# Mixer-phase interleaving rework: two generator lanes, inline convolution input, and changed buffer ownership for column sums and evacuation tiles

A Trainium2 kernel in Tile, reviewed for correctness before it was run.

## The reference

~~~python
import jax, jax.numpy as jnp
from jax import lax
import numpy as np
D_MODEL = 2048
BATCH = 1
SEQ = 256
DEPTH = 2
MIX_WIDTH = D_MODEL
N_MIXERS = 4
GROUP_WIDTH = MIX_WIDTH // N_MIXERS
GMLP_CHUNK = 128
GMLP_GROUPS = 8
GMLP_GROUP_DIM = GROUP_WIDTH // GMLP_GROUPS
DIFF_HEAD_DIM = 64
DIFF_HEADS = GROUP_WIDTH // (2 * DIFF_HEAD_DIM)
ATTN_BLOCK = 128
DIL_HEAD_DIM = 64
DIL_HEADS = GROUP_WIDTH // DIL_HEAD_DIM
DIL_PATTERNS = ((128, 1), (512, 4), (2048, 16))
CONV_WIDTH = 31
CONV_CH = GROUP_WIDTH
D_FF = 4 * D_MODEL
N_IN_SPLITS = 10
IN_WIDTH = N_IN_SPLITS * GROUP_WIDTH
N_ALIBI_HEADS = DIFF_HEADS + DIL_HEADS
NORM_EPS = 1e-6
kernel_name = "hybrid_parallel_gmlp_diffattn_dilated_conformer"
def rmsnorm(x, g):
    xf = x.astype(jnp.float32)
    y = xf * lax.rsqrt(jnp.mean(xf * xf, axis=-1, keepdims=True) + NORM_EPS)
    return (y * g.astype(jnp.float32)).astype(x.dtype)
def layernorm_noparam(x):
    xf = x.astype(jnp.float32)
    mu = jnp.mean(xf, axis=-1, keepdims=True)
    xc = xf - mu
    y = xc * lax.rsqrt(jnp.mean(xc * xc, axis=-1, keepdims=True) + NORM_EPS)
    return y.astype(x.dtype)
def alibi_slopes():
    i = jnp.arange(1, N_ALIBI_HEADS + 1, dtype=jnp.float32)
    s = 2.0 ** (-8.0 * i / N_ALIBI_HEADS)
    diff_idx = np.arange(0, N_ALIBI_HEADS, 3)
    dil_idx = np.array([j for j in range(N_ALIBI_HEADS) if j % 3 != 0])
    return s[diff_idx], s[dil_idx]
def gmlp_mixer(u, v, w_s, b_s):
    B, S, _ = u.shape
    u = jax.nn.gelu(u)
    v = layernorm_noparam(jax.nn.gelu(v))
    nc = S // GMLP_CHUNK
    vc = v.reshape(B, nc, GMLP_CHUNK, GMLP_GROUPS, GMLP_GROUP_DIM)
    causal = jnp.tril(jnp.ones((GMLP_CHUNK, GMLP_CHUNK), dtype=bool))
    w = jnp.where(causal[None], w_s, jnp.zeros_like(w_s))
    z = jnp.einsum('gts,bcsgd->bctgd', w, vc) + b_s.T[None, None, :, :, None]
    return u * z.reshape(B, S, GROUP_WIDTH)
def diff_attention(q, k, v, lam, lam_init, subln_g, slopes):
    B, S = q.shape[:2]
    nb = S // ATTN_BLOCK
    scale = DIFF_HEAD_DIM ** -0.5
    key_pos = jnp.arange(S)
    qb = q.reshape(B, nb, ATTN_BLOCK, DIFF_HEADS, 2, DIFF_HEAD_DIM).transpose(1, 0, 2, 3, 4, 5)
    def block(args):
        qi, start = args
        s = jnp.einsum('bqhcd,bkhcd->bhcqk', qi, k).astype(jnp.float32) * scale
        dist = (start + jnp.arange(ATTN_BLOCK))[:, None] - key_pos[None, :]
        bias = -slopes[:, None, None, None] * dist.astype(jnp.float32)
        s = jnp.where(dist >= 0, s + bias, -jnp.inf)
        p = jax.nn.softmax(s, axis=-1)
        a = p[:, :, 0] - lam * p[:, :, 1]
        return jnp.einsum('bhqk,bkhe->bqhe', a.astype(v.dtype), v)
    o = lax.map(block, (qb, jnp.arange(nb) * ATTN_BLOCK))
    o = o.transpose(1, 0, 2, 3, 4).reshape(B, S, DIFF_HEADS, 2 * DIFF_HEAD_DIM)
    o = rmsnorm(o, subln_g) * (1.0 - lam_init)
    return o.reshape(B, S, GROUP_WIDTH)
def dilated_attention(q, k, v, slopes):
    B, S, H, dh = q.shape
    scale = dh ** -0.5
    results = []
    for window, dil in DIL_PATTERNS:
        n = window // dil
        seg = n * dil
        sp = -(-S // seg) * seg
        nb = sp // seg
        def to_classes(t):
            t = jnp.pad(t, ((0, 0), (0, sp - S), (0, 0), (0, 0)))
            t = t.reshape(B, sp // dil, dil, H, dh).transpose(0, 2, 3, 1, 4)
            return t.reshape(B, dil, H, nb, n, dh)
        def with_prev(t):
            prev = jnp.pad(t, ((0, 0), (0, 0), (0, 0), (1, 0), (0, 0), (0, 0)))[:, :, :, :-1]
            return jnp.concatenate([prev, t], axis=4)
        def from_classes(t):
            e = t.shape[-1]
            t = t.reshape(B, dil, H, sp // dil, e).transpose(0, 3, 1, 2, 4).reshape(B, sp, H, e)
            return t[:, :S]
        qc = to_classes(q)
        kb = with_prev(to_classes(k))
        vb = with_prev(to_classes(v))
        s = jnp.einsum('brhcqd,brhckd->brhcqk', qc, kb).astype(jnp.float32) * scale
        step = n + jnp.arange(n)[:, None] - jnp.arange(2 * n)[None, :]
        has_key = (jnp.arange(nb)[:, None, None] > 0) | (jnp.arange(2 * n)[None, None, :] >= n)
        valid = (step >= 0) & (step <= n) & has_key
        bias = -slopes[:, None, None, None] * (step * dil).astype(jnp.float32)
        s = jnp.where(valid, s + bias, -jnp.inf)
        m = jnp.max(s, axis=-1, keepdims=True)
        p = jnp.exp(s - m)
        l = jnp.sum(p, axis=-1, keepdims=True)
        o = jnp.einsum('brhcqk,brhckd->brhcqd', p.astype(v.dtype), vb).astype(jnp.float32)
        results.append((from_classes(m), from_classes(l), from_classes(o)))
    m_all = results[0][0]
    for m_i, _, _ in results[1:]:
        m_all = jnp.maximum(m_all, m_i)
    num = sum(jnp.exp(m_i - m_all) * o_i for m_i, _, o_i in results)
    den = sum(jnp.exp(m_i - m_all) * l_i for m_i, l_i, _ in results)
    return (num / den).astype(q.dtype).reshape(B, S, GROUP_WIDTH)
def conformer_conv(a, gate, w_dw, b_dw, norm_g):
    h = a * jax.nn.sigmoid(gate)
    h = lax.conv_general_dilated(
        h, w_dw[:, None, :].astype(h.dtype), window_strides=(1,), padding=[(CONV_WIDTH - 1, 0)],
        dimension_numbers=('NWC', 'WIO', 'NWC'), feature_group_count=CONV_CH)
    h = rmsnorm(h + b_dw, norm_g)
    return jax.nn.silu(h)
def setup_inputs(seed: int = 0) -> dict:
    key = jax.random.key(seed)
    ks = jax.random.split(key, 20)
    L, f32 = DEPTH, jnp.float32
    nrm = lambda k, shape, scale: jax.random.normal(k, shape, f32) * scale
    gain = lambda k, shape: 1.0 + 0.1 * jax.random.normal(k, shape, f32)
    return {
        "x": jax.random.normal(ks[0], (BATCH, SEQ, D_MODEL), f32),
        "g_mix_pre": gain(ks[1], (L, D_MODEL)),
        "g_mix_post": gain(ks[2], (L, D_MODEL)),
        "w_in": nrm(ks[3], (L, D_MODEL, IN_WIDTH), D_MODEL ** -0.5),
        "gmlp_w": nrm(ks[4], (L, GMLP_GROUPS, GMLP_CHUNK, GMLP_CHUNK), GMLP_CHUNK ** -0.5),
        "gmlp_b": gain(ks[5], (L, GMLP_GROUPS, GMLP_CHUNK)),
        "diff_lam": nrm(ks[6], (L, 4, DIFF_HEAD_DIM), 0.1),
        "diff_subln": gain(ks[7], (L, 2 * DIFF_HEAD_DIM)),
        "conv_w": nrm(ks[8], (L, CONV_WIDTH, CONV_CH), CONV_WIDTH ** -0.5),
        "conv_b": nrm(ks[9], (L, CONV_CH), 0.02),
        "conv_norm": gain(ks[10], (L, CONV_CH)),
        "w_out": nrm(ks[11], (L, MIX_WIDTH, D_MODEL), MIX_WIDTH ** -0.5),
        "g_ffn_pre": gain(ks[12], (L, D_MODEL)),
        "g_ffn_post": gain(ks[13], (L, D_MODEL)),
        "w_ff1": nrm(ks[14], (L, D_MODEL, D_FF), D_MODEL ** -0.5),
        "w_ff2": nrm(ks[15], (L, D_FF, D_MODEL), D_FF ** -0.5),
    }
def reference(x, g_mix_pre, g_mix_post, w_in, gmlp_w, gmlp_b, diff_lam, diff_subln,
              conv_w, conv_b, conv_norm, w_out, g_ffn_pre, g_ffn_post, w_ff1, w_ff2):
    B, S, _ = x.shape
    slopes_diff, slopes_dil = alibi_slopes()
    for li in range(DEPTH):
        h = rmsnorm(x, g_mix_pre[li])
        proj = jnp.einsum('bsd,de->bse', h, w_in[li])
        a_u, a_v, b_q, b_k, b_v, c_q, c_k, c_v, d_a, d_g = jnp.split(proj, N_IN_SPLITS, axis=-1)
        out_a = gmlp_mixer(a_u, a_v, gmlp_w[li], gmlp_b[li])
        lam_init = 0.8 - 0.6 * float(np.exp(-0.3 * li))
        lp = diff_lam[li].astype(jnp.float32)
        lam = jnp.exp(jnp.sum(lp[0] * lp[1])) - jnp.exp(jnp.sum(lp[2] * lp[3])) + lam_init
        out_b = diff_attention(
            b_q.reshape(B, S, DIFF_HEADS, 2, DIFF_HEAD_DIM),
            b_k.reshape(B, S, DIFF_HEADS, 2, DIFF_HEAD_DIM),
            b_v.reshape(B, S, DIFF_HEADS, 2 * DIFF_HEAD_DIM),
            lam, lam_init, diff_subln[li], slopes_diff)
        out_c = dilated_attention(
            c_q.reshape(B, S, DIL_HEADS, DIL_HEAD_DIM),
            c_k.reshape(B, S, DIL_HEADS, DIL_HEAD_DIM),
            c_v.reshape(B, S, DIL_HEADS, DIL_HEAD_DIM),
            slopes_dil)
        out_d = conformer_conv(d_a, d_g, conv_w[li], conv_b[li], conv_norm[li])
        mixed = jnp.concatenate([out_a, out_b, out_c, out_d], axis=-1)
        x = x + rmsnorm(jnp.einsum('bse,ed->bsd', mixed, w_out[li]), g_mix_post[li])
        h = rmsnorm(x, g_ffn_pre[li])
        f = jnp.square(jax.nn.relu(jnp.einsum('bsd,df->bsf', h, w_ff1[li])))
        x = x + rmsnorm(jnp.einsum('bsf,fd->bsd', f, w_ff2[li]), g_ffn_post[li])
    return x
_drawn_inputs = setup_inputs
def setup_inputs(seed=0):
    import zlib
    import numpy as np
    out = dict(_drawn_inputs(seed))
    spreads = {}
    factors = {'conv_b': 2.862}
    for name, (base, spread) in spreads.items():
        noise = np.random.default_rng([zlib.crc32(name.encode()), seed]).standard_normal(out[name].shape)
        drawn = base * np.exp(spread * noise) if base else spread * noise
        out[name] = __import__('jax').numpy.asarray(drawn.astype(out[name].dtype))
    for name, factor in factors.items():
        out[name] = (out[name] * factor).astype(out[name].dtype)
    return out
~~~

## The kernel before

This version deadlocked:

~~~text
DeadlockException: Deadlock detected!
Tile ch_921 (needed by I-922, InstMemset from kernel.py::242) is waiting for a slot of tag 'ch' (without tag= or offset=, a tile's tag is its name) of pool 'mx0' (bufs=2); all of that tag's slots are held by ch_480, ch_720.
Tile dag_640 (needed by I-643, InstTensorTensor from kernel.py::186) is waiting for a slot of tag 'dag' (without tag= or offset=, a tile's tag is its name) of pool 'mx0' (bufs=4); all of that tag's slots are held by dag_432, dag_436, dag_524, dag_582.
Tile w22_726 (needed by I-727, InstDMACopy from kernel.py::104) is waiting for a slot of tag 'w' of pool 'wpool' (bufs=3); all of that tag's slots are held by w19_636, w20_668, w21_694.
If the tiles on a line above must be live at the same time, raise bufs= for their tag or give some of them another tag.
  line 576, in kernel: with tile.TileContext(nc) as tc:
~~~

~~~python
import math
from contextlib import ExitStack
import numpy as np
import concourse.bass as bass
import concourse.tile as tile
from concourse import mybir
from concourse.masks import make_identity
from concourse._compat import with_exitstack
F32 = mybir.dt.float32
F32R = mybir.dt.float32r
AF = mybir.ActivationFunctionType
ALU = mybir.AluOpType
AX = mybir.AxisListType
PSUM = bass.MemoryType.PSUM
P = 128
L = 2
D = 2048
T = 256
GW = 512
FF = 8192
KD = D // P
EPS = 1e-6
TAPS = 31
PAD = TAPS - 1
HALF = 8
N_HEADS_ALL = 12
MASKED = 3.0e38
W_BUFS, H_BUFS, G4 = 3, 6, 4
SLOPES = 2.0 ** (-8.0 * np.arange(1, N_HEADS_ALL + 1) / N_HEADS_ALL)
DIFF_SLOPES = [float(SLOPES[j]) for j in range(0, N_HEADS_ALL, 3)]
DIL_SLOPES = [float(SLOPES[j]) for j in range(N_HEADS_ALL) if j % 3 != 0]
SCALE = 64 ** -0.5
LAM_INIT = [0.8 - 0.6 * float(np.exp(-0.3 * li)) for li in range(L)]
A_U, A_V, B_Q, B_K, B_V, C_Q, C_K, C_V, D_A, D_G = range(10)
IN_ORDER = []
for i in range(4):
    IN_ORDER += [("c", D_A, i), ("c", D_G, i)]
IN_ORDER += [("t", C_V, 0)]
for i in range(4):
    IN_ORDER += [("c", C_Q, i), ("c", C_K, i)]
IN_ORDER += [("t", B_V, 0)]
for i in range(4):
    IN_ORDER += [("c", B_Q, i), ("c", B_K, i)]
IN_ORDER += [("t", A_V, 0)]
IN_ORDER += [("c", A_U, i) for i in range(4)]
OUT_GROUPS = (3, 2, 1, 0)
PG_MIX_PRE, PG_MIX_POST, PG_FFN_PRE, PG_FFN_POST = 0, 16, 32, 48
P_CONV_B, P_CONV_N, P_SUBLN, P_CONV_W = 64, 68, 72, 73
NPAR = P_CONV_W + 4 * TAPS
@with_exitstack
def trunk_kernel(ctx, tc, xT, wu, par, gw, gb, lam, dist, mult, out):
    nc = tc.nc
    ctx.enter_context(tc.manual_schedule())
    const = ctx.enter_context(tc.tile_pool(name="const", bufs=1))
    big = ctx.enter_context(tc.tile_pool(name="big", bufs=1))
    wpool = ctx.enter_context(tc.tile_pool(name="wpool", bufs=W_BUFS))
    hpool = ctx.enter_context(tc.tile_pool(name="hpool", bufs=H_BUFS))
    ev = ctx.enter_context(tc.tile_pool(name="ev", bufs=2))
    st = ctx.enter_context(tc.tile_pool(name="st", bufs=1))
    tiny = ctx.enter_context(tc.tile_pool(name="tiny", bufs=2))
    pacc = ctx.enter_context(tc.tile_pool(name="pacc", bufs=4, space=PSUM))
    psc = ctx.enter_context(tc.tile_pool(name="psc", bufs=2, space=PSUM))
    ptr = ctx.enter_context(tc.tile_pool(name="ptr", bufs=1, space=PSUM))
    po = ctx.enter_context(tc.tile_pool(name="po", bufs=1, space=PSUM))
    V, S, G, PE = nc.vector, nc.scalar, nc.gpsimd, nc.tensor
    X = big.tile([P, KD, T], F32, name="X")
    for q in range(4):
        nc.sync.dma_start(X[:, 4 * q : 4 * q + 4, :], xT[:, 4 * q : 4 * q + 4, :])
    prm = const.tile([P, L, NPAR], F32, name="prm")
    G.dma_start(prm, par)
    dist_sb = const.tile([P, 3, P], F32, name="dist_sb")
    G.dma_start(dist_sb, dist)
    mult_sb = const.tile([P, 3, P], F32, name="mult_sb")
    G.dma_start(mult_sb, mult)
    ones = const.tile([P, P], F32, name="ones")
    G.memset(ones, 1.0)
    epst = const.tile([P, 1], F32, name="epst")
    G.memset(epst, EPS)
    ident = const.tile([P, P], F32, name="ident")
    make_identity(nc, ident)
    def par_ap(li, c):
        return prm[:, li, c : c + 1]
    lamv = const.tile([P, L], F32, name="lamv")
    with tc.tile_pool(name="lam", bufs=1) as lpool:
        lamt = lpool.tile([P, L, 4, 64], F32, name="lamt")
        G.dma_start(lamt.rearrange("p l a d -> p (l a d)"), lam.rearrange("l a d -> (l a d)").partition_broadcast(P))
        lp = lpool.tile([P, L, 2, 64], F32, name="lp")
        V.tensor_tensor(lp, lamt[:, :, 0:4:2, :], lamt[:, :, 1:4:2, :], ALU.mult)
        ls = lpool.tile([P, L, 2], F32, name="ls")
        V.reduce_sum(ls, lp, axis=AX.X)
        le = lpool.tile([P, L, 2], F32, name="le")
        S.activation(le, ls, AF.Exp)
        for li in range(L):
            V.scalar_tensor_tensor(lamv[:, li : li + 1], le[:, li, 0:1], LAM_INIT[li], le[:, li, 1:2], ALU.add, ALU.subtract)
    subg = const.tile([P, L], F32, name="subg")
    for li in range(L):
        V.tensor_scalar(subg[:, li : li + 1], par_ap(li, P_SUBLN), 1.0 - LAM_INIT[li], None, ALU.mult)
    n_units = wu.shape[0]
    wt, wh, wl = {}, {}, {}
    state = {"dma": 0, "split": 0}
    def load_one():
        u = state["dma"]
        t = wpool.tile([P, HALF * P], F32, tag="w", name=f"w{u}")
        nc.sync.dma_start(t, wu[u])
        wt[u] = t
        state["dma"] += 1
    def split_to(i):
        while state["split"] <= min(i, n_units - 1):
            u = state["split"]
            while state["dma"] <= u:
                load_one()
            t = wt.pop(u)
            h = hpool.tile([P, HALF * P], F32R, tag="h", name=f"h{u}")
            l = hpool.tile([P, HALF * P], F32R, tag="l", name=f"l{u}")
            S.activation(h, t, AF.Copy)
            V.tensor_tensor(l, t, h.bitcast(F32), ALU.subtract)
            wh[u], wl[u] = h, l
            state["split"] += 1
            if state["dma"] < min(u + 1 + W_BUFS, n_units):
                load_one()
    unit = [0]
    gens = []
    def pump():
        for g in list(gens):
            try:
                next(g)
            except StopIteration:
                gens.remove(g)
    def mm_c(ps, u, k, rhs, kk):
        w = slice(k * P, (k + 1) * P)
        PE.matmul(ps, wh[u][:, w], rhs[:, kk, :], start=kk == 0, stop=False)
        PE.matmul(ps[:, T:], wl[u][:, w], rhs[:, kk, 0:T], start=False, stop=kk == KD - 1)
    def done(u):
        wh.pop(u)
        wl.pop(u)
    def unit_c(rhs):
        ps = pacc.tile([P, 2 * T], F32, tag="acc", name=f"acc{unit[0]}")
        for half in range(2):
            u = unit[0]
            unit[0] += 1
            split_to(u)
            for k in range(HALF):
                if k == HALF // 2:
                    pump()
                kk = half * HALF + k
                mm_c(ps, u, k, rhs, kk)
            done(u)
            split_to(u + H_BUFS - 1)
            pump()
        return ps
    def group_c(rhs):
        pss = [pacc.tile([P, 2 * T], F32, tag="acc", name=f"accg{unit[0]}_{j}") for j in range(4)]
        for q in range(4):
            u = unit[0]
            unit[0] += 2
            split_to(u + 1)
            for k in range(4):
                for j in range(4):
                    mm_c(pss[j], u + j // 2, (j % 2) * 4 + k, rhs, 4 * q + k)
            done(u)
            done(u + 1)
            split_to(u + H_BUFS)
        return pss
    def unit_t(xhl):
        pss = [pacc.tile([P, GW], F32, tag="acc", name=f"acct{unit[0]}_{t}") for t in range(2)]
        for e in range(8):
            u = unit[0]
            unit[0] += 1
            split_to(u)
            for k in range(2):
                kk = 2 * e + k
                w = slice(k * GW, (k + 1) * GW)
                for t in range(2):
                    h = xhl[:, kk, t * P : (t + 1) * P]
                    l = xhl[:, kk, T + t * P : T + (t + 1) * P]
                    PE.matmul(pss[t], h, wh[u][:, w], start=kk == 0, stop=False)
                    PE.matmul(pss[t], h, wl[u][:, w], start=False, stop=False)
                    PE.matmul(pss[t], l, wh[u][:, w], start=False, stop=kk == KD - 1)
                pump()
            done(u)
            split_to(u + H_BUFS - 1)
        return pss
    def evac(ps, u):
        r = ev.tile([P, T], F32, tag="evr", name="evr")
        S.activation(r, ps[:, T:], AF.Copy)
        V.tensor_tensor(u, ps[:, 0:T], r, ALU.add)
        return u
    def etile(tag, bufs=2):
        return ev.tile([P, T], F32, tag=tag, name=tag, bufs=bufs)
    def rsqrt(ss, n, shape, tag):
        pool, tmp = (st, "big") if shape[1] == T else (tiny, tag)
        a = pool.tile(shape, F32, tag=tmp + "a", name=tag + "a")
        V.tensor_scalar(a, ss, 1.0 / n, EPS, ALU.mult, ALU.add)
        s = pool.tile(shape, F32, tag=tmp + "s", name=tag + "s")
        S.activation(s, ss, AF.Sqrt, bias=epst, scale=1.0 / n)
        r0 = pool.tile(shape, F32, tag=tmp + "r", name=tag + "r0")
        V.reciprocal(r0, s)
        V.tensor_tensor(a, a, r0, ALU.mult)
        V.scalar_tensor_tensor(a, a, -0.5, r0, ALU.mult, ALU.mult)
        r = pool.tile(shape, F32, tag=tag, name=tag)
        V.scalar_tensor_tensor(r, a, 1.5, r0, ALU.add, ALU.mult)
        return r
    def col_sum(ss):
        ps = po.tile([P, T], F32, tag="o", name="colsum")
        PE.matmul(ps, ones, ss, start=True, stop=True)
        return ps
    def hi_lo(dst, kk, src, scale=1.0):
        h = dst[:, kk, 0:T]
        S.activation(h, src, AF.Copy, scale=scale)
        if isinstance(scale, float):
            V.tensor_tensor(dst[:, kk, T:], src, h.bitcast(F32), ALU.subtract)
        else:
            V.scalar_tensor_tensor(dst[:, kk, T:], src, scale, h.bitcast(F32), ALU.mult, ALU.subtract)
    def residual(rb, yg, xhl, li, gcol, first=False):
        for k in range(KD):
            xk = X[:, k, :]
            if not first:
                V.tensor_tensor(yg[:, k, :], yg[:, k, :], rb, ALU.mult)
                V.tensor_tensor(xk, xk, yg[:, k, :], ALU.add)
            hi_lo(xhl, k, xk, par_ap(li, gcol + k))
    def add_square(ss, x, first):
        if first:
            S.activation(ss, x, AF.Square)
        else:
            sq = etile("sq")
            S.activation(sq, x, AF.Square)
            V.tensor_tensor(ss, ss, sq, ALU.add)
    def x_stats():
        ss = st.tile([P, T], F32, tag="ss", name="ssx")
        for k in range(KD):
            add_square(ss, X[:, k, :], k == 0)
        return ss
    def y_out(ps, m, yg, ss, li, gcol, add):
        y = evac(ps, etile("u", 4))
        if add:
            V.tensor_tensor(y, y, yg[:, m, :], ALU.add)
        add_square(ss, y, m == 0)
        S.activation(yg[:, m, :], y, AF.Copy, scale=par_ap(li, gcol + m))
    def conv_gen(li, i, a, g, acc):
        S.activation(g, g, AF.Sigmoid)
        h = mx.tile([P, PAD + T], F32, tag="ch", name="ch")
        G.memset(h[:, 0:PAD], 0.0)
        yield
        V.tensor_tensor(h[:, PAD:], a, g, ALU.mult)
        yield
        w = lambda j: par_ap(li, P_CONV_W + i * TAPS + j)
        V.tensor_scalar(acc, h[:, 0:T], w(0), par_ap(li, P_CONV_B + i), ALU.mult, ALU.add)
        for j in range(1, TAPS):
            V.scalar_tensor_tensor(acc, h[:, j : j + T], w(j), acc, ALU.mult, ALU.add)
            if j % 2 == 0:
                yield
    def conv_all(li, parts, mhl):
        acc = mx.tile([P, 4, T], F32, tag="g4", name="cacc", bufs=G4)
        for i in range(4):
            while i not in parts:
                yield
            yield from conv_gen(li, i, *parts[i], acc[:, i, :])
        ss = mx.tile([P, T], F32, tag="css", name="css", bufs=1)
        for i in range(4):
            add_square(ss, acc[:, i, :], i == 0)
            yield
        ps = col_sum(ss)
        yield
        rb = rsqrt(ps, GW, [P, T], "crb")
        yield
        for i in range(4):
            hn = acc[:, i, :]
            V.tensor_tensor(hn, hn, rb, ALU.mult)
            so = mx.tile([P, T], F32, tag="ot", name="cso")
            S.activation(so, hn, AF.Silu, scale=par_ap(li, P_CONV_N + i))
            yield
            hi_lo(mhl, i, so)
            yield
    def scores(q, k, slopes):
        s2 = mx.tile([P, 2, 3, P], F32, tag="s2", name="s2", bufs=3)
        pss = []
        for j in range(2):
            r = slice(64 * j, 64 * j + 64)
            ps = psc.tile([P, 3 * P], F32, tag="sc", name="sc")
            PE.matmul(ps[:, 0:P], q[r, 0:P], k[r, 0:P], start=True, stop=True)
            PE.matmul(ps[:, P:], q[r, P:T], k[r, 0:T], start=True, stop=True)
            pss.append(ps)
        yield
        for j in range(2):
            V.scalar_tensor_tensor(
                s2[:, j].rearrange("p a b -> p (a b)"), pss[j], SCALE / slopes[j],
                dist_sb.rearrange("p a b -> p (a b)"), ALU.mult, ALU.subtract)
        yield
        m = tiny.tile([P, 2, 2], F32, tag="m", name="m")
        V.reduce_max(m[:, :, 0], s2[:, :, 0, :], axis=AX.X)
        V.reduce_max(m[:, :, 1], s2[:, :, 1:3, :], axis=AX.XY)
        nm = tiny.tile([P, 2, 2], F32, tag="nm", name="nm")
        for j in range(2):
            V.tensor_scalar(nm[:, j], m[:, j], -slopes[j], None, ALU.mult)
        yield
        return s2, nm
    BLK = (slice(0, 1), slice(1, 3))
    def transposed(p):
        ps = ptr.tile([P, 3, P], F32, tag="tr", name="tr")
        for b in range(3):
            PE.transpose(ps[:, b, :], p[:, b, :], ident)
        yield
        pt = mx.tile([P, 3, P], F32, tag="pt", name="pt", bufs=2)
        S.activation(pt, ps, AF.Copy)
        yield
        return pt
    def values(o, c0, pt, v, w):
        PE.matmul(o[:, 0, c0], pt[:, 0, :], v[:, 0, w], start=True, stop=True)
        PE.matmul(o[:, 1, c0], pt[:, 1, :], v[:, 0, w], start=True, stop=False)
        PE.matmul(o[:, 1, c0], pt[:, 2, :], v[:, 1, w], start=False, stop=True)
    def dil_gen(li, pr, q, k, v, mhl):
        slopes = DIL_SLOPES[2 * pr : 2 * pr + 2]
        s2, nm = yield from scores(q, k, slopes)
        p = mx.tile([P, 2, 3, P], F32, tag="s2", name="p2", bufs=3)
        for j in range(2):
            for b in range(2):
                S.activation(p[:, j, BLK[b]], s2[:, j, BLK[b]], AF.Exp, bias=nm[:, j, b : b + 1], scale=slopes[j])
        yield
        l = tiny.tile([P, 2, 2], F32, tag="l", name="l")
        pm = mx.tile([P, 2, 3, P], F32, tag="s2", name="pm", bufs=3)
        for j in range(2):
            for b in range(2):
                V.scalar_tensor_tensor(pm[:, j, BLK[b]], p[:, j, BLK[b]], 1.0, mult_sb[:, BLK[b]], ALU.mult, ALU.mult, accum_out=l[:, j, b : b + 1])
        rl = tiny.tile([P, 2, 2], F32, tag="rl", name="rl")
        V.reciprocal(rl, l)
        yield
        o = None
        for j in range(2):
            pt = yield from transposed(pm[:, j])
            if o is None:
                o = po.tile([P, 2, P], F32, tag="o", name="od")
            h = 2 * pr + j
            values(o, slice(64 * j, 64 * j + 64), pt, v, slice(64 * h, 64 * h + 64))
        yield
        on = mx.tile([P, 2, P], F32, tag="on", name="on")
        V.tensor_tensor(
            on.rearrange("p b (j d) -> p b j d", j=2), o.rearrange("p b (j d) -> p b j d", j=2),
            rl.rearrange("p j b -> p b j").unsqueeze(3).to_broadcast([P, 2, 2, 64]), ALU.mult)
        yield
        ps = ptr.tile([P, T], F32, tag="tr", name="trd")
        for b in range(2):
            PE.transpose(ps[:, b * P : (b + 1) * P], on[:, b, :], ident)
        yield
        ot = mx.tile([P, T], F32, tag="ot", name="ot")
        V.tensor_copy(ot, ps)
        yield
        hi_lo(mhl, 4 + pr, ot)
        yield
    def diff_gen(li, h, q, k, v, mhl):
        slopes = [DIFF_SLOPES[h]] * 2
        s2, nm = yield from scores(q, k, slopes)
        p = mx.tile([P, 2, 3, P], F32, tag="s2", name="p2", bufs=3)
        l = tiny.tile([P, 2, 2], F32, tag="l", name="l")
        for j in range(2):
            for b in range(2):
                S.activation(p[:, j, BLK[b]], s2[:, j, BLK[b]], AF.Exp, bias=nm[:, j, b : b + 1], scale=slopes[j], accum_out=l[:, j, b : b + 1])
        yield
        rl = tiny.tile([P, 2, 2], F32, tag="rl", name="rl")
        V.reciprocal(rl, l)
        r1 = tiny.tile([P, 2], F32, tag="r1", name="r1")
        V.tensor_scalar(r1, rl[:, 1], lamv[:, li : li + 1], None, ALU.mult)
        both = mx.tile([P, 2, 3, P], F32, tag="s2", name="a2", bufs=3)
        a, tmp = both[:, 0], both[:, 1]
        for b in range(2):
            V.tensor_scalar(tmp[:, BLK[b]], p[:, 1, BLK[b]], r1[:, b : b + 1], None, ALU.mult)
        for b in range(2):
            V.scalar_tensor_tensor(a[:, BLK[b]], p[:, 0, BLK[b]], rl[:, 0, b : b + 1], tmp[:, BLK[b]], ALU.mult, ALU.subtract)
        yield
        pt = yield from transposed(a)
        o = po.tile([P, 2, P], F32, tag="o", name="ob")
        values(o, slice(0, P), pt, v, slice(h * P, (h + 1) * P))
        yield
        ss = tiny.tile([P, 2], F32, tag="oss", name="oss")
        junk = mx.tile([P, 2, P], F32, tag="on", name="junk")
        for b in range(2):
            S.activation(junk[:, b, :], o[:, b, :], AF.Square, accum_out=ss[:, b : b + 1])
        yield
        rs = rsqrt(ss, P, [P, 2], "ors")
        on = mx.tile([P, 2, P], F32, tag="on", name="onb")
        for b in range(2):
            V.tensor_scalar(on[:, b, :], o[:, b, :], rs[:, b : b + 1], None, ALU.mult)
        yield
        ps = ptr.tile([P, T], F32, tag="tr", name="trb")
        for b in range(2):
            PE.transpose(ps[:, b * P : (b + 1) * P], on[:, b, :], ident)
        yield
        ot = mx.tile([P, T], F32, tag="ot", name="ot")
        V.tensor_copy(ot, ps)
        yield
        hi_lo(mhl, 8 + h, ot, subg[:, li : li + 1])
        yield
    def gate_gen(li, vg, wT, bb, zs):
        vn = mx.tile([P, 2, GW], F32, tag="g4", name="vn", bufs=G4)
        for c in range(2):
            s6 = tiny.tile([P, 6], F32, tag="s6", name="s6")
            V.bn_stats(s6, vg[:, c, :])
            mv = tiny.tile([P, 2], F32, tag="mv", name="mv")
            V.bn_aggr(mv, s6)
            yield
            rs = rsqrt(mv[:, 1:2], 1, [P, 1], "vrs")
            V.tensor_scalar(vn[:, c, :], vg[:, c, :], mv[:, 0:1], rs, ALU.subtract, ALU.mult)
            yield
        zb = mx.tile([P, 4, 2, P], F32, tag="g4", name="zb", bufs=G4)
        for i in range(4):
            z = po.tile([P, 2, P], F32, tag="o", name="z")
            for c in range(2):
                for j in range(2):
                    g = 2 * i + j
                    PE.matmul(z[64 * j : 64 * j + 64, c, :], vn[:, c, 64 * g : 64 * g + 64], wT[:, g, :], start=True, stop=True)
            yield
            V.tensor_tensor(zb[:, i], z, bb[:, i, :].unsqueeze(1).to_broadcast([P, 2, P]), ALU.add)
            zs.append(zb[:, i])
            yield
    ffn = None
    for li in range(L):
        xhl = big.tile([P, KD, 2 * T], F32R, tag="xhl", name=f"xhl{li}")
        if li == 0:
            residual(None, None, xhl, li, PG_MIX_PRE, first=True)
        else:
            residual(rb, yg, xhl, li, PG_MIX_PRE)
            ffn.close()
        ss = x_stats()
        mix = ExitStack()
        mx = mix.enter_context(tc.tile_pool(name=f"mx{li}", bufs=2, reuse_waits="tile"))
        mhl = big.tile([P, KD, 2 * T], F32R, tag="mhl", name=f"mhl{li}")
        parts, chans, vtok, zs = {}, {}, {}, []
        gens.append(conv_all(li, parts, mhl))
        def mtile(tag, bufs):
            return mx.tile([P, T], F32, tag=tag, name=tag, bufs=bufs)
        us = [evac(ps, mtile("dag", 4)) for ps in group_c(xhl)]
        rbx = rsqrt(col_sum(ss), D, [P, T], "rbx")
        pt_ = po.tile([P, 2], F32, tag="o", name="sst")
        for t in range(2):
            PE.matmul(pt_[:, t : t + 1], ss[:, t * P : (t + 1) * P], ones[:, 0:1], start=True, stop=True)
        rtok = rsqrt(pt_, D, [P, 2], "rtok")
        for n, (kind, grp, i) in enumerate(IN_ORDER):
            if kind == "t":
                pss = unit_t(xhl)
                vs = mx.tile([P, 2, GW], F32, tag="g4", name="vt", bufs=G4)
                for t in range(2):
                    S.activation(vs[:, t, :], pss[t], AF.Gelu_apprx_tanh if grp == A_V else AF.Copy, scale=rtok[:, t : t + 1])
                vtok[grp] = vs
                if grp == A_V:
                    wT = mx.tile([P, 8, P], F32, tag="g4", name="wT", bufs=G4)
                    G.dma_start(wT, gw[li])
                    G.affine_select(wT, wT, pattern=[[0, 8], [1, P]], compare_op=ALU.is_ge, fill=0.0, base=0, channel_multiplier=-1)
                    bb = mx.tile([P, 4, P], F32, tag="bb", name="bb", bufs=1)
                    for g in range(8):
                        G.dma_start(bb[64 * (g % 2) : 64 * (g % 2) + 64, g // 2, :], gb[li, g].partition_broadcast(64))
                    gens.append(gate_gen(li, vs, wT, bb, zs))
                continue
            c = us[n] if n < 4 else evac(unit_c(xhl), mtile("dag" if grp in (D_A, D_G) else "qk", 4))
            V.tensor_tensor(c, c, rbx, ALU.mult)
            chans[grp, i] = c
            if grp == D_G:
                parts[i] = (chans[D_A, i], c)
            elif grp == C_K:
                gens.append(dil_gen(li, i, chans[C_Q, i], c, vtok[C_V], mhl))
            elif grp == B_K:
                gens.append(diff_gen(li, i, chans[B_Q, i], c, vtok[B_V], mhl))
            elif grp == A_U:
                while len(zs) <= i:
                    pump()
                S.activation(c, c, AF.Gelu_apprx_tanh)
                oa = mtile("ot", 2)
                V.tensor_tensor(oa, c, zs[i].rearrange("p c t -> p (c t)"), ALU.mult)
                hi_lo(mhl, 12 + i, oa)
        while gens:
            pump()
        mix.close()
        ffn = ExitStack()
        fp = ffn.enter_context(tc.tile_pool(name=f"fp{li}", bufs=1, reuse_waits="tile"))
        yg = fp.tile([P, KD, T], F32, tag="yg", name=f"yg{li}")
        ss = st.tile([P, T], F32, tag="ss", name="ssy")
        for m in range(KD):
            y_out(unit_c(mhl), m, yg, ss, li, PG_MIX_POST, False)
        rb = rsqrt(col_sum(ss), D, [P, T], "rb")
        xhl = big.tile([P, KD, 2 * T], F32R, tag="xhl", name=f"fhl{li}")
        residual(rb, yg, xhl, li, PG_FFN_PRE)
        ssx = x_stats()
        yg = fp.tile([P, KD, T], F32, tag="yg", name=f"yf{li}")
        for blk in range(4):
            fhl = big.tile([P, KD, 2 * T], F32R, tag="mhl", name=f"f{li}_{blk}")
            def ff_out(u, j):
                V.tensor_tensor(u, u, rbx, ALU.mult)
                f = fp.tile([P, T], F32, tag="f", name="f", bufs=2)
                V.scalar_tensor_tensor(f, u, 0.0, u, ALU.max, ALU.mult)
                hi_lo(fhl, j, f)
            us = []
            if blk == 0:
                us = [evac(ps, etile("u", 4)) for ps in group_c(xhl)]
                rbx = rsqrt(col_sum(ssx), D, [P, T], "rbx")
            for j in range(KD):
                ff_out(us[j] if j < len(us) else evac(unit_c(xhl), etile("u", 4)), j)
            if blk == 3:
                ss = st.tile([P, T], F32, tag="ss", name="ssf")
            for m in range(KD):
                ps = unit_c(fhl)
                if blk == 3:
                    y_out(ps, m, yg, ss, li, PG_FFN_POST, True)
                elif blk == 0:
                    evac(ps, yg[:, m, :])
                else:
                    y = evac(ps, etile("u", 4))
                    V.tensor_tensor(yg[:, m, :], yg[:, m, :], y, ALU.add)
        rb = rsqrt(col_sum(ss), D, [P, T], "rb")
    for k in range(KD):
        V.tensor_tensor(yg[:, k, :], yg[:, k, :], rb, ALU.mult)
        V.tensor_tensor(X[:, k, :], X[:, k, :], yg[:, k, :], ALU.add)
        if k % 4 == 3:
            nc.sync.dma_start(out[:, k - 3 : k + 1, :], X[:, k - 3 : k + 1, :])
    ffn.close()
def _pack_weights(w_in, w_out, w_ff1, w_ff2):
    parts = []
    def blocked(w):
        k, n = w.shape
        return w.reshape(k // 1024, 8, P, n // P, P).transpose(3, 0, 2, 1, 4).reshape(n // P, k // 1024, P, 1024)
    def grouped(b):
        b = b.reshape(2, 2, 2, P, 2, 4 * P)
        return b.transpose(2, 4, 0, 3, 1, 5).reshape(-1, P, 1024)
    for li in range(L):
        w = w_in[li]
        first = []
        rest = []
        for kind, grp, i in IN_ORDER:
            if kind == "c":
                b = blocked(w[:, grp * GW + i * P : grp * GW + (i + 1) * P])[0]
            else:
                b = w[:, grp * GW : (grp + 1) * GW].reshape(8, 2, P, GW).transpose(0, 2, 1, 3).reshape(8, P, 1024)
            (first if len(first) < 4 else rest).append(b)
        parts.append(grouped(np.stack(first)))
        parts += rest
        wo = np.concatenate([w_out[li][g * GW : (g + 1) * GW] for g in OUT_GROUPS])
        parts.append(blocked(wo).reshape(-1, P, 1024))
        f1 = blocked(w_ff1[li])
        for blk in range(4):
            b = f1[blk * KD : (blk + 1) * KD]
            if blk == 0:
                parts.append(grouped(b[:4]))
                b = b[4:]
            parts.append(b.reshape(-1, P, 1024))
            parts.append(blocked(w_ff2[li][blk * D : (blk + 1) * D]).reshape(-1, P, 1024))
    return np.ascontiguousarray(np.concatenate(parts))
def _shape_constants():
    r = np.arange(P)
    own = r[:, None] - r[None, :]
    d = np.stack([own, own + P, own], 1)
    dist = np.where(d >= 0, d, MASKED).astype(np.float32)
    mult = np.where(d >= 0, (d <= 128) * 1 + (d % 4 == 0) * 1 + (d % 16 == 0) * 1, 0).astype(np.float32)
    return dist, mult
def kernel(x, g_mix_pre, g_mix_post, w_in, gmlp_w, gmlp_b, diff_lam, diff_subln,
           conv_w, conv_b, conv_norm, w_out, g_ffn_pre, g_ffn_post, w_ff1, w_ff2):
    import concourse.bacc as _bacc
    from concourse.bass_utils import run_bass_kernel_spmd as _run
    def cols(a):
        return np.asarray(a).reshape(L, -1, P).transpose(2, 0, 1)
    f = [np.asarray(a) for a in (w_in, w_out, w_ff1, w_ff2)]
    dist, mult = _shape_constants()
    cw = np.asarray(conv_w).reshape(L, TAPS, 4, P).transpose(3, 0, 2, 1).reshape(P, L, 4 * TAPS)
    par = np.concatenate([cols(g_mix_pre), cols(g_mix_post), cols(g_ffn_pre), cols(g_ffn_post),
                          cols(conv_b), cols(conv_norm), cols(diff_subln), cw], axis=2)
    arrays = {
        "xT": np.asarray(x)[0].reshape(T, KD, P).transpose(2, 1, 0),
        "wu": _pack_weights(*f),
        "par": par,
        "gw": np.asarray(gmlp_w).transpose(0, 3, 1, 2),
        "gb": np.asarray(gmlp_b),
        "lam": np.asarray(diff_lam),
        "dist": dist,
        "mult": mult,
    }
    arrays = {f"in_{k}": np.ascontiguousarray(v) for k, v in arrays.items()}
    nc = _bacc.Bacc("TRN2", target_bir_lowering=False, num_devices=1)
    args = [nc.dram_tensor(n, a.shape, mybir.dt.from_np(a.dtype), kind="ExternalInput").ap() for n, a in arrays.items()]
    args.append(nc.dram_tensor("out_0", (P, KD, T), F32, kind="ExternalOutput").ap())
    with tile.TileContext(nc) as tc:
        trunk_kernel(tc, *args)
    r = _run(nc, [arrays], core_ids=[0])
    y = r.results[0]["out_0"]
    return np.ascontiguousarray(y.transpose(2, 1, 0).reshape(1, T, D))
~~~

## The change

The kernel hides the mixer work (convolution, dilated and differential attention, gating) between projection matmuls by stepping generators from inside the matmul loops. This version puts the convolution in one lane and runs the attention and gate generators one after another in a second lane. The convolution input is built as soon as its two projections exist, and new query tiles are held back until older pairs have been scored, so that each tag's slots are free when needed. Column sums move to the score PSUM pool, and the `u` tiles move into the feed-forward pool to make SBUF room for four `ch` tiles.

~~~diff
--- before.py
+++ after.py
@@ -118,15 +118,17 @@
             state["split"] += 1
             if state["dma"] < min(u + 1 + W_BUFS, n_units):
                 load_one()
     unit = [0]
-    gens = []
+    lanes = [[], []]
     def pump():
-        for g in list(gens):
-            try:
-                next(g)
-            except StopIteration:
-                gens.remove(g)
+        for lane in lanes:
+            while lane:
+                try:
+                    next(lane[0])
+                    break
+                except StopIteration:
+                    lane.pop(0)
     def mm_c(ps, u, k, rhs, kk):
         w = slice(k * P, (k + 1) * P)
         PE.matmul(ps, wh[u][:, w], rhs[:, kk, :], start=kk == 0, stop=False)
         PE.matmul(ps[:, T:], wl[u][:, w], rhs[:, kk, 0:T], start=False, stop=kk == KD - 1)
@@ -139,15 +141,14 @@
             u = unit[0]
             unit[0] += 1
             split_to(u)
             for k in range(HALF):
-                if k == HALF // 2:
+                if k % 2 == 0:
                     pump()
                 kk = half * HALF + k
                 mm_c(ps, u, k, rhs, kk)
             done(u)
             split_to(u + H_BUFS - 1)
-            pump()
         return ps
     def group_c(rhs):
         pss = [pacc.tile([P, 2 * T], F32, tag="acc", name=f"accg{unit[0]}_{j}") for j in range(4)]
         for q in range(4):
@@ -200,9 +201,9 @@
         r = pool.tile(shape, F32, tag=tag, name=tag)
         V.scalar_tensor_tensor(r, a, 1.5, r0, ALU.add, ALU.mult)
         return r
     def col_sum(ss):
-        ps = po.tile([P, T], F32, tag="o", name="colsum")
+        ps = psc.tile([P, T], F32, tag="sc", name="colsum")
         PE.matmul(ps, ones, ss, start=True, stop=True)
         return ps
     def hi_lo(dst, kk, src, scale=1.0):
         h = dst[:, kk, 0:T]
@@ -230,33 +231,32 @@
         for k in range(KD):
             add_square(ss, X[:, k, :], k == 0)
         return ss
     def y_out(ps, m, yg, ss, li, gcol, add):
-        y = evac(ps, etile("u", 4))
+        y = evac(ps, fp.tile([P, T], F32, tag="u", name="u", bufs=4))
         if add:
             V.tensor_tensor(y, y, yg[:, m, :], ALU.add)
         add_square(ss, y, m == 0)
         S.activation(yg[:, m, :], y, AF.Copy, scale=par_ap(li, gcol + m))
-    def conv_gen(li, i, a, g, acc):
+    def conv_in(a, g):
         S.activation(g, g, AF.Sigmoid)
-        h = mx.tile([P, PAD + T], F32, tag="ch", name="ch")
+        h = mx.tile([P, PAD + T], F32, tag="ch", name="ch", bufs=4)
         G.memset(h[:, 0:PAD], 0.0)
-        yield
         V.tensor_tensor(h[:, PAD:], a, g, ALU.mult)
-        yield
+        return h
+    def conv_gen(li, i, h, acc):
         w = lambda j: par_ap(li, P_CONV_W + i * TAPS + j)
         V.tensor_scalar(acc, h[:, 0:T], w(0), par_ap(li, P_CONV_B + i), ALU.mult, ALU.add)
         for j in range(1, TAPS):
             V.scalar_tensor_tensor(acc, h[:, j : j + T], w(j), acc, ALU.mult, ALU.add)
-            if j % 2 == 0:
-                yield
+            yield
     def conv_all(li, parts, mhl):
         acc = mx.tile([P, 4, T], F32, tag="g4", name="cacc", bufs=G4)
         for i in range(4):
             while i not in parts:
                 yield
-            yield from conv_gen(li, i, *parts[i], acc[:, i, :])
-        ss = mx.tile([P, T], F32, tag="css", name="css", bufs=1)
+            yield from conv_gen(li, i, parts[i], acc[:, i, :])
+        ss = st.tile([P, T], F32, tag="ss", name="css")
         for i in range(4):
             add_square(ss, acc[:, i, :], i == 0)
             yield
         ps = col_sum(ss)
@@ -279,8 +279,9 @@
             ps = psc.tile([P, 3 * P], F32, tag="sc", name="sc")
             PE.matmul(ps[:, 0:P], q[r, 0:P], k[r, 0:P], start=True, stop=True)
             PE.matmul(ps[:, P:], q[r, P:T], k[r, 0:T], start=True, stop=True)
             pss.append(ps)
+        scored.append(1)
         yield
         for j in range(2):
             V.scalar_tensor_tensor(
                 s2[:, j].rearrange("p a b -> p (a b)"), pss[j], SCALE / slopes[j],
@@ -422,10 +423,10 @@
         ss = x_stats()
         mix = ExitStack()
         mx = mix.enter_context(tc.tile_pool(name=f"mx{li}", bufs=2, reuse_waits="tile"))
         mhl = big.tile([P, KD, 2 * T], F32R, tag="mhl", name=f"mhl{li}")
-        parts, chans, vtok, zs = {}, {}, {}, []
-        gens.append(conv_all(li, parts, mhl))
+        parts, chans, vtok, zs, scored, started = {}, {}, {}, [], [], 0
+        lanes[0].append(conv_all(li, parts, mhl))
         def mtile(tag, bufs):
             return mx.tile([P, T], F32, tag=tag, name=tag, bufs=bufs)
         us = [evac(ps, mtile("dag", 4)) for ps in group_c(xhl)]
         rbx = rsqrt(col_sum(ss), D, [P, T], "rbx")
@@ -435,8 +436,11 @@
         rtok = rsqrt(pt_, D, [P, 2], "rtok")
         for n, (kind, grp, i) in enumerate(IN_ORDER):
             if kind == "t":
                 pss = unit_t(xhl)
+                if grp == A_V:
+                    while len(lanes[1]) > 4:
+                        pump()
                 vs = mx.tile([P, 2, GW], F32, tag="g4", name="vt", bufs=G4)
                 for t in range(2):
                     S.activation(vs[:, t, :], pss[t], AF.Gelu_apprx_tanh if grp == A_V else AF.Copy, scale=rtok[:, t : t + 1])
                 vtok[grp] = vs
@@ -446,27 +450,31 @@
                     G.affine_select(wT, wT, pattern=[[0, 8], [1, P]], compare_op=ALU.is_ge, fill=0.0, base=0, channel_multiplier=-1)
                     bb = mx.tile([P, 4, P], F32, tag="bb", name="bb", bufs=1)
                     for g in range(8):
                         G.dma_start(bb[64 * (g % 2) : 64 * (g % 2) + 64, g // 2, :], gb[li, g].partition_broadcast(64))
-                    gens.append(gate_gen(li, vs, wT, bb, zs))
+                    lanes[1].append(gate_gen(li, vs, wT, bb, zs))
                 continue
+            if grp in (C_Q, B_Q):
+                while started - len(scored) > 1:
+                    pump()
+                started += 1
             c = us[n] if n < 4 else evac(unit_c(xhl), mtile("dag" if grp in (D_A, D_G) else "qk", 4))
             V.tensor_tensor(c, c, rbx, ALU.mult)
             chans[grp, i] = c
             if grp == D_G:
-                parts[i] = (chans[D_A, i], c)
+                parts[i] = conv_in(chans[D_A, i], c)
             elif grp == C_K:
-                gens.append(dil_gen(li, i, chans[C_Q, i], c, vtok[C_V], mhl))
+                lanes[1].append(dil_gen(li, i, chans[C_Q, i], c, vtok[C_V], mhl))
             elif grp == B_K:
-                gens.append(diff_gen(li, i, chans[B_Q, i], c, vtok[B_V], mhl))
+                lanes[1].append(diff_gen(li, i, chans[B_Q, i], c, vtok[B_V], mhl))
             elif grp == A_U:
                 while len(zs) <= i:
                     pump()
                 S.activation(c, c, AF.Gelu_apprx_tanh)
                 oa = mtile("ot", 2)
                 V.tensor_tensor(oa, c, zs[i].rearrange("p c t -> p (c t)"), ALU.mult)
                 hi_lo(mhl, 12 + i, oa)
-        while gens:
+        while any(lanes):
             pump()
         mix.close()
         ffn = ExitStack()
         fp = ffn.enter_context(tc.tile_pool(name=f"fp{li}", bufs=1, reuse_waits="tile"))
@@ -487,12 +495,12 @@
                 V.scalar_tensor_tensor(f, u, 0.0, u, ALU.max, ALU.mult)
                 hi_lo(fhl, j, f)
             us = []
             if blk == 0:
-                us = [evac(ps, etile("u", 4)) for ps in group_c(xhl)]
+                us = [evac(ps, fp.tile([P, T], F32, tag="u", name="u", bufs=4)) for ps in group_c(xhl)]
                 rbx = rsqrt(col_sum(ssx), D, [P, T], "rbx")
             for j in range(KD):
-                ff_out(us[j] if j < len(us) else evac(unit_c(xhl), etile("u", 4)), j)
+                ff_out(us[j] if j < len(us) else evac(unit_c(xhl), fp.tile([P, T], F32, tag="u", name="u", bufs=4)), j)
             if blk == 3:
                 ss = st.tile([P, T], F32, tag="ss", name="ssf")
             for m in range(KD):
                 ps = unit_c(fhl)
@@ -500,9 +508,9 @@
                     y_out(ps, m, yg, ss, li, PG_FFN_POST, True)
                 elif blk == 0:
                     evac(ps, yg[:, m, :])
                 else:
-                    y = evac(ps, etile("u", 4))
+                    y = evac(ps, fp.tile([P, T], F32, tag="u", name="u", bufs=4))
                     V.tensor_tensor(yg[:, m, :], yg[:, m, :], y, ALU.add)
         rb = rsqrt(col_sum(ss), D, [P, T], "rb")
     for k in range(KD):
         V.tensor_tensor(yg[:, k, :], yg[:, k, :], rb, ALU.mult)
~~~

## The check

The check is the build for the chip, then a run in the instruction-level simulator with its race detector on. The run must end, and the outputs must be finite and agree with the reference within bounds. The ways it can end:

A. it passes
B. a data race: two accesses to the same memory (SBUF, PSUM or DRAM) that nothing orders, a PSUM bank conflict among them
C. a semaphore race: a wait that different increments can meet, or an increment or clear that is not ordered with a wait and can change what the wait sees
D. deadlock or hang: instructions wait on each other for ever, whether the build finds the cycle, the simulator stops, or the run times out
E. NaN or inf turns up in an output or on the way
F. wrong values: finite, but they differ from the reference by more than the check allows
G. a read of memory that was never written or still holds another tile's data, or an access out of bounds
H. the build refuses the kernel: no space, an operand or instruction that the hardware rules do not allow, or a check of the builder such as low-precision accumulation
I. the chip stops the program with an error

## The review, before the run

Under `tc.manual_schedule()` each engine keeps program order. Vector stood at a `dag` write while the reads that would free a slot came later on Vector. The test for each tag is therefore this: at a tile's first write, fewer than `bufs` older tiles may have accesses still to be emitted. If that holds everywhere, the earliest unfinished instruction can always run.

**Pump budget.** `unit_c` pumps 8 times and `unit_t` 16 times. A `dil_gen` has 14 steps, a `diff_gen` 13 and a `gate_gen` 12. Each Q/K pair gives 16 pumps, so each attention generator ends before the next is appended. The last dilated one ends inside `B_V`, the last differential one inside `A_V`. The guard loops terminate, because the generators they wait for are already queued.

**`dag` (4).** `group_c` fills all four. `parts[i] = conv_in(chans[D_A, i], c)` now emits their last reads before the fifth is written. The old cycle is gone.

**`ch` (4).** Four tiles per layer, four slots.

**`qk` (4).** `while started - len(scored) > 1` leaves at most one unscored pair before a new one. At `A_U` 0 every pair has been scored during the pumps of `A_V`.

**`g4` (4).** The convolution takes 120 tap steps and 14 tail steps, ending at pump 134, inside `B_Q` 0. So `cacc` is dead before `A_V`. The C_V tile is dead by then too, and the B_V tile before the gate. The gate phase holds `vt`, `wT`, `vn` and `zb`: exactly four.

**`s2` (3), `pt`, `on`, `tr`, `o`.** Lane 1 is serial, and each earlier tile's reads come before the next allocation that needs its slot.

**`ot` (2).** Each lane holds at most one at a time. `A_U` uses its own inline after the convolution has ended.

**`st` `ss` (1).** `css` is first written at pump 121. The `ssx` reads (`col_sum`, the `sst` matmuls) come before any pump.

**`sc` (2), now shared with `colsum`.** This is the place that deserves the least trust. Scores hold both slots from one step to the next. The convolution's column sum falls at pump 125; the last dilated scores are written at 113 and read at 114, and the first differential scores come after 144. Even if they met, the lane-1 Vector reads follow in the same pump and do not need the column sum, so no cycle closes.

**Weights.** `h` and `l` hold five live tiles before the next write, of six slots. `w` holds at most three of three. `acc` is evacuated before its slots are needed again.

**Feed-forward `u` (4).** The four grouped tiles are consumed by `ff_out` for j 0 to 3 before the fifth is written. `yg` and `f` are used in order.

**Space.** The outer pools need about 161.7 KB per partition and `mx` about 47.6 KB: 209,312 bytes against about 212,800 usable. The earlier version needed more and reached scheduling. PSUM uses 4+2+1+1 = 8 banks.

**Closures.** `fp`, `mx` and `scored` are assigned before the nested functions run, and `scored` and `started` are reset per layer.

**PSUM flags.** Each group starts with `start=True`. The PSUM page of the Trainium skill says that such a matmul clears the bank's bits and not its data, so packed score blocks and `values` halves survive. Hi/lo accumulators stay within their own bank.

**Uninitialised reads.** `mhl` rows 0–3, 4–7, 8–11 and 12–15 are all written before `unit_c(mhl)`. The pad of `ch` is zeroed.

**Numerics.** `grouped` matches `group_c`'s unit and column indices. `OUT_GROUPS` matches the row order of `mhl`. Tap order, `mult` counts, the finite mask, the lambda term and the Newton step agree with the reference. The change alters order, not arithmetic.

**Races.** Tile derives the dependencies. Pools that reuse memory close after their last accesses have been emitted.

Chances: A 82%, B 3%, C 1%, D 6%, E 1%, F 3%, G 1%, H 2%, I 1%.
Forecast: A.

## The result

The version passed the check.

## Why

The earlier report decides the main point. In the old order the last reads of convolution channel 1's two dag tiles stood in `conv_gen`, reached only through the generators. `unit_c` pumped 4 times. Channel 0 took steps 1 to 17, so channel 1's `V.tensor_tensor(h[:, PAD:], a, g, ALU.mult)` came at pump 19. The seventh `dag` tile (D_A 3) was written by `evac` after pump 12.

In code order on Vector, then, the waiter (the seventh tile's `evac` add) stands before the holder's release (channel 1's multiply). The add waits for a slot, and the multiply waits behind the add. The report fits: `dag_640` waits on four earlier tiles. The `ch` and `w` lines follow from the same stalled Vector queue.

**`dag`.** `parts[i] = conv_in(chans[D_A, i], c)` now emits the last reads as soon as the gate tile exists. Channels 0 and 1 are consumed before the fifth `dag` tile is written.

**`ch`.** Early input needs more slots. `conv_in` for channel 2 is emitted after 16 pumps, while channel 0's last tap comes at pump 30. With `bufs=2` kept, channel 2's multiply would wait for taps that stand behind it on Vector, a new cycle (not run). `bufs=4` gives every channel its own slot.

**Space.** By the review's count the mixer phase takes 209,312 of about 212,800 bytes. With the four `u` tiles still in `ev` it would be 213,408, which is too much (not run). The `fp` move pays for the `ch` slots.

**Lane 1.** Each Q/K pair now gives 16 pumps, and the longest attention generator has 14 steps. Each one ends before the next is appended, so three `s2` slots and one `o` slot serve one generator at a time.

**`g4`.** The convolution ends at pump 134. The last B_V read is at pump 200, and A_V's `vs` is written after pump 208. So `cacc` and both earlier value tiles are dead when `vs`, `wT`, `vn` and `zb` need four slots.

**`ss`.** `css` shares the single slot of `ss` in `st`. The last reads of `ssx` are `col_sum(ss)` and the two `sst` matmuls, emitted before the first pump, while `css` is first written at pump 121. After its own column sum at pump 125, the slot is free for `ssy`.

**`sc`.** The column sum at pump 125 falls between the last dilated scores (written at 113, read at 114) and the first differential scores (145).

**Numbers.** The arithmetic and the accumulation order within each tile are unchanged. Each PSUM group opens with `start=True` and has no other opening in its bank before it closes.

**What is not settled.** No run leaves one part out, so the need for the `colsum` move is not shown. By these counts no guard loop (`started - len(scored) > 1`, `len(lanes[1]) > 4`, `len(zs) <= i`) makes a single trip, and the final `while any(lanes)` finds both lanes empty. The pass therefore says nothing about the guards at another pump rate. The order of the race-free schedule is known only from the code.

## On a chip

No chip run is shown, so speed and on-chip accuracy stay open. The Trainium skill's ScalarE page says activation functions are spline approximations that are not fp32-exact, and nothing shown says whether the simulator reproduces them bit for bit. Here Exp, Sigmoid, Gelu and Silu go unrefined into the result, while `rsqrt` adds a Newton step after Sqrt.

## The review in hindsight

The forecast was right. The deciding step was the per-tag test, that fewer than `bufs` older tiles may have accesses still to be emitted, applied to `dag`: "now emits their last reads before the fifth is written." The pump numbers (134 for the convolution, 125 for the column sum) then closed `g4` and `sc` with counts.

One step is right but can be sharpened. For `qk` the review credits the guard: "`while started - len(scored) > 1` leaves at most one unscored pair before a new one." Counted out, `started - len(scored)` is never above 1 when the loop is reached, because each pair's scores are emitted during the next pair's or next value unit's pumps. The pump budget already keeps `qk` safe here, and the guard's body never runs.

The `ch` line, "Four tiles per layer, four slots", is correct. It does not say that two slots would have closed a new cycle once the input was built early.

## What to carry to other kernels

When generators are stepped from inside another loop, number the steps. For each tag, compare the step that emits a tile's last access with the step that first writes the tile taking its slot; the earlier report here shows the cycle when that access stands later on the same in-order engine. Moving a consumer earlier can free one tag and lengthen the life of the next, so recount that tag's slots and the SBUF total. Check also whether guard loops make any trip at all, since a pass does not test those that never run.
